# Placement of the router's slot-index tiles in SBUF (`slf`, `shi`, `slo`) and the layout of the regions they share

A Trainium2 kernel in raw Bass, reviewed for correctness before it was run.

## The reference

~~~python
import math
import jax
import jax.numpy as jnp
from jax import lax
import numpy as np
D_MODEL = 1024
BATCH = 1
SEQ = 1024
DEPTH = 1
HEAD_DIM = 64
NSA_HEADS = 8
NSA_KV_GROUPS = 2
CMP_BLOCK = 32
CMP_STRIDE = 16
CMP_HIDDEN = 256
SLC_BLOCK = 64
SLC_TOPK = 16
WINDOW = 512
FOX_HEADS = 4
DIFF_HEADS = 4
DIFF_QK_DIM = HEAD_DIM // 2
N_GROUPS = 4
EXPERTS_PER_GROUP = 8
N_EXPERTS = N_GROUPS * EXPERTS_PER_GROUP
TOPK_IN_GROUP = 2
D_EXPERT = 256
Q_BLOCK = 128
SLC_Q_BLOCK = 64
RMS_EPS = 1e-6
NEG_INF = -1e30
FORCE_SCORE = 1e4
NSA_Q = NSA_HEADS * HEAD_DIM
NSA_KV = NSA_KV_GROUPS * HEAD_DIM
NSA_GATE = NSA_HEADS * 3
FOX_W = FOX_HEADS * HEAD_DIM
DIFF_W = DIFF_HEADS * HEAD_DIM
MIX_WIDTH = NSA_Q + FOX_W + DIFF_W
IN_WIDTHS = (NSA_Q, NSA_KV, NSA_KV, NSA_KV, NSA_KV, NSA_KV, NSA_KV, NSA_GATE,
             FOX_W, FOX_W, FOX_W, FOX_HEADS, DIFF_W, DIFF_W, DIFF_W)
D_IN = sum(IN_WIDTHS)
kernel_name = "hybrid_nsa_fox_diff_hmoe"
def _rmsnorm(x, g):
    xf = x.astype(jnp.float32)
    y = xf * lax.rsqrt(jnp.mean(xf * xf, axis=-1, keepdims=True) + RMS_EPS)
    return (y * g.astype(jnp.float32)).astype(x.dtype)
def _masked_softmax(logits, mask):
    logits = jnp.where(mask, logits.astype(jnp.float32), NEG_INF)
    return jnp.where(mask, jax.nn.softmax(logits, axis=-1), 0.0)
def _alibi_slopes(n):
    return jnp.asarray(2.0 ** (-8.0 * np.arange(1, n + 1) / n), dtype=jnp.float32)
def _lambda_init(layer):
    return 0.8 - 0.6 * math.exp(-0.3 * layer)
def _nsa_mixer(q, kc, vc, ks, vs, kw, vw, gate_logits,
               cmp_k_pe, cmp_k_w1, cmp_k_w2, cmp_v_pe, cmp_v_w1, cmp_v_w2):
    B, T, _ = q.shape
    G, HG, HD = NSA_KV_GROUPS, NSA_HEADS // NSA_KV_GROUPS, HEAD_DIM
    scale = HD ** -0.5
    slopes = _alibi_slopes(NSA_HEADS).reshape(G, HG)[:, :, None, None]
    qh = q.reshape(B, T, G, HG, HD).transpose(0, 2, 3, 1, 4)
    def kvh(a):
        return a.reshape(B, T, G, HD).transpose(0, 2, 1, 3)
    kc, vc, ks, vs, kw, vw = (kvh(a) for a in (kc, vc, ks, vs, kw, vw))
    pos = jnp.arange(T)
    n_cmp = (T - CMP_BLOCK) // CMP_STRIDE + 1
    tok = np.arange(n_cmp)[:, None] * CMP_STRIDE + np.arange(CMP_BLOCK)[None, :]
    def compress(a, pe, w1, w2):
        blk = (a[:, :, tok, :] + pe).reshape(B, G, n_cmp, CMP_BLOCK * HD)
        return jax.nn.gelu(blk @ w1) @ w2
    k_cmp = compress(kc, cmp_k_pe, cmp_k_w1, cmp_k_w2)
    v_cmp = compress(vc, cmp_v_pe, cmp_v_w1, cmp_v_w2)
    cmp_end = jnp.arange(n_cmp) * CMP_STRIDE + CMP_BLOCK - 1
    dist_c = (pos[:, None] - cmp_end[None, :]).astype(jnp.float32)
    s_cmp = jnp.einsum('bghtd,bgcd->bghtc', qh, k_cmp) * scale - slopes * dist_c
    p_cmp = _masked_softmax(s_cmp, dist_c >= 0)
    o_cmp = jnp.einsum('bghtc,bgcd->bghtd', p_cmp.astype(v_cmp.dtype), v_cmp)
    n_sel = T // SLC_BLOCK
    top_n = min(SLC_TOPK, n_sel)
    c_start = np.arange(n_cmp) * CMP_STRIDE
    s_start = np.arange(n_sel) * SLC_BLOCK
    overlap = np.clip(np.minimum(c_start[:, None] + CMP_BLOCK, s_start[None, :] + SLC_BLOCK)
                      - np.maximum(c_start[:, None], s_start[None, :]), 0, None) / CMP_BLOCK
    overlap = jnp.asarray(overlap, dtype=jnp.float32)
    imp = jnp.einsum('bghtc,cj->bgtj', p_cmp, overlap)
    cur = pos // SLC_BLOCK
    j = jnp.arange(n_sel)
    valid = j[None, :] <= cur[:, None]
    forced = (j[None, :] == 0) | (j[None, :] == cur[:, None]) | (j[None, :] == cur[:, None] - 1)
    imp = jnp.where(valid, jnp.where(forced, FORCE_SCORE, imp), NEG_INF)
    _, sel_idx = lax.top_k(imp, top_n)
    ks_b = ks.reshape(B, G, n_sel, SLC_BLOCK, HD)
    vs_b = vs.reshape(B, G, n_sel, SLC_BLOCK, HD)
    nq = T // SLC_Q_BLOCK
    q_chunks = qh.reshape(B, G, HG, nq, SLC_Q_BLOCK, HD).transpose(3, 0, 1, 2, 4, 5)
    idx_chunks = sel_idx.reshape(B, G, nq, SLC_Q_BLOCK, top_n).transpose(2, 0, 1, 3, 4)
    pos_chunks = pos.reshape(nq, SLC_Q_BLOCK)
    b_ix = jnp.arange(B)[:, None, None, None]
    g_ix = jnp.arange(G)[None, :, None, None]
    n_keys = top_n * SLC_BLOCK
    def slc_block(args):
        qc, ic, pc = args
        k_sel = ks_b[b_ix, g_ix, ic].reshape(B, G, SLC_Q_BLOCK, n_keys, HD)
        v_sel = vs_b[b_ix, g_ix, ic].reshape(B, G, SLC_Q_BLOCK, n_keys, HD)
        kpos = (ic[..., None] * SLC_BLOCK + jnp.arange(SLC_BLOCK)).reshape(B, G, SLC_Q_BLOCK, n_keys)
        dist = (pc[:, None] - kpos).astype(jnp.float32)[:, :, None]
        s = jnp.einsum('bghqd,bgqkd->bghqk', qc, k_sel) * scale - slopes * dist
        p = _masked_softmax(s, dist >= 0)
        return jnp.einsum('bghqk,bgqkd->bghqd', p.astype(v_sel.dtype), v_sel)
    o_slc = lax.map(slc_block, (q_chunks, idx_chunks, pos_chunks))
    o_slc = o_slc.transpose(1, 2, 3, 0, 4, 5).reshape(B, G, HG, T, HD)
    nb = T // Q_BLOCK
    span = WINDOW + Q_BLOCK
    kw_p = jnp.pad(kw, ((0, 0), (0, 0), (WINDOW, 0), (0, 0)))
    vw_p = jnp.pad(vw, ((0, 0), (0, 0), (WINDOW, 0), (0, 0)))
    q_blocks = qh.reshape(B, G, HG, nb, Q_BLOCK, HD).transpose(3, 0, 1, 2, 4, 5)
    def win_block(args):
        qb, i = args
        start = i * Q_BLOCK
        kb = lax.dynamic_slice_in_dim(kw_p, start, span, axis=2)
        vb = lax.dynamic_slice_in_dim(vw_p, start, span, axis=2)
        qpos = start + jnp.arange(Q_BLOCK)
        kpos = start - WINDOW + jnp.arange(span)
        dist = (qpos[:, None] - kpos[None, :]).astype(jnp.float32)
        mask = (dist >= 0) & (dist < WINDOW) & (kpos[None, :] >= 0)
        s = jnp.einsum('bghqd,bgkd->bghqk', qb, kb) * scale - slopes * dist
        p = _masked_softmax(s, mask)
        return jnp.einsum('bghqk,bgkd->bghqd', p.astype(vb.dtype), vb)
    o_win = lax.map(win_block, (q_blocks, jnp.arange(nb)))
    o_win = o_win.transpose(1, 2, 3, 0, 4, 5).reshape(B, G, HG, T, HD)
    gates = jax.nn.sigmoid(gate_logits).reshape(B, T, G, HG, 3).transpose(0, 2, 3, 1, 4)
    o = gates[..., 0:1] * o_cmp + gates[..., 1:2] * o_slc + gates[..., 2:3] * o_win
    return o.transpose(0, 3, 1, 2, 4).reshape(B, T, NSA_Q)
def _fox_mixer(q, k, v, f_logit):
    B, T, _ = q.shape
    H, HD = FOX_HEADS, HEAD_DIM
    scale = HD ** -0.5
    qh = q.reshape(B, T, H, HD).transpose(0, 2, 1, 3)
    kh = k.reshape(B, T, H, HD).transpose(0, 2, 1, 3)
    vh = v.reshape(B, T, H, HD).transpose(0, 2, 1, 3)
    log_f = jax.nn.log_sigmoid(f_logit.astype(jnp.float32)).transpose(0, 2, 1)
    cum = jnp.cumsum(log_f, axis=-1)
    nb = T // Q_BLOCK
    q_blocks = qh.reshape(B, H, nb, Q_BLOCK, HD).transpose(2, 0, 1, 3, 4)
    c_blocks = cum.reshape(B, H, nb, Q_BLOCK).transpose(2, 0, 1, 3)
    pos_blocks = jnp.arange(T).reshape(nb, Q_BLOCK)
    kpos = jnp.arange(T)
    def blk(args):
        qb, cb, pb = args
        s = jnp.einsum('bhqd,bhkd->bhqk', qb, kh) * scale + (cb[..., None] - cum[:, :, None, :])
        p = _masked_softmax(s, pb[:, None] >= kpos[None, :])
        return jnp.einsum('bhqk,bhkd->bhqd', p.astype(vh.dtype), vh)
    o = lax.map(blk, (q_blocks, c_blocks, pos_blocks))
    return o.transpose(1, 0, 3, 2, 4).reshape(B, T, FOX_W)
def _diff_mixer(q, k, v, lam, subln, lambda_init):
    B, T, _ = q.shape
    H, d, HD = DIFF_HEADS, DIFF_QK_DIM, HEAD_DIM
    scale = d ** -0.5
    qh = q.reshape(B, T, H, 2, d).transpose(0, 2, 3, 1, 4)
    kh = k.reshape(B, T, H, 2, d).transpose(0, 2, 3, 1, 4)
    vh = v.reshape(B, T, H, HD).transpose(0, 2, 1, 3)
    lam_f = lam.astype(jnp.float32)
    lam_full = jnp.exp(jnp.sum(lam_f[0] * lam_f[1])) - jnp.exp(jnp.sum(lam_f[2] * lam_f[3])) + lambda_init
    slopes = _alibi_slopes(H)[:, None, None, None]
    nb = T // Q_BLOCK
    q_blocks = qh.reshape(B, H, 2, nb, Q_BLOCK, d).transpose(3, 0, 1, 2, 4, 5)
    pos_blocks = jnp.arange(T).reshape(nb, Q_BLOCK)
    kpos = jnp.arange(T)
    def blk(args):
        qb, pb = args
        dist = (pb[:, None] - kpos[None, :]).astype(jnp.float32)
        s = jnp.einsum('bhiqd,bhikd->bhiqk', qb, kh) * scale - slopes * dist
        p = _masked_softmax(s, dist >= 0)
        attn = p[:, :, 0] - lam_full * p[:, :, 1]
        return jnp.einsum('bhqk,bhkd->bhqd', attn.astype(vh.dtype), vh)
    o = lax.map(blk, (q_blocks, pos_blocks))
    o = o.transpose(1, 0, 3, 2, 4).reshape(B, T, H, HD)
    o = _rmsnorm(o, subln) * (1.0 - lambda_init)
    return o.reshape(B, T, DIFF_W)
def _hier_moe(h, w_grp, b_grp, w_exp, b_exp, w_e_gate, w_e_up, w_e_down):
    B, T, D = h.shape
    hf = h.reshape(B * T, D)
    n = hf.shape[0]
    rows = jnp.arange(n)
    grp_logits = (hf @ w_grp).astype(jnp.float32) + b_grp.astype(jnp.float32)
    grp_prob = jax.nn.softmax(grp_logits, axis=-1)
    grp = jnp.argmax(grp_logits, axis=-1)
    grp_gate = grp_prob[rows, grp][:, None]
    exp_logits = ((hf @ w_exp).astype(jnp.float32) + b_exp.astype(jnp.float32)).reshape(n, N_GROUPS, EXPERTS_PER_GROUP)
    in_grp = exp_logits[rows, grp]
    top_val, top_idx = lax.top_k(in_grp, TOPK_IN_GROUP)
    w_top = jax.nn.softmax(top_val, axis=-1) * grp_gate
    eid = grp[:, None] * EXPERTS_PER_GROUP + top_idx
    gate = jnp.sum(jax.nn.one_hot(eid, N_EXPERTS, dtype=jnp.float32) * w_top[..., None], axis=1)
    gate = gate.astype(hf.dtype)
    out = jnp.zeros_like(hf)
    for e in range(N_EXPERTS):
        a = hf @ w_e_gate[e]
        u = hf @ w_e_up[e]
        out = out + (jax.nn.silu(a) * u * gate[:, e:e + 1]) @ w_e_down[e]
    return out.reshape(B, T, D)
def setup_inputs(seed: int = 0) -> dict:
    key = jax.random.key(seed)
    ks = jax.random.split(key, 24)
    L, D = DEPTH, D_MODEL
    def nrm(k, shape, fan_in):
        return jax.random.normal(k, shape, jnp.float32) * fan_in ** -0.5
    def small(k, shape, s):
        return s * jax.random.normal(k, shape, jnp.float32)
    return {
        'x': jax.random.normal(ks[0], (BATCH, SEQ, D), jnp.float32),
        'norm_attn': 1.0 + small(ks[1], (L, D), 0.02),
        'w_in': nrm(ks[2], (L, D, D_IN), D),
        'b_gate': small(ks[3], (L, NSA_GATE), 0.02),
        'b_fgt': 2.0 + 2.0 * jax.random.uniform(ks[4], (L, FOX_HEADS), jnp.float32),
        'cmp_k_pe': small(ks[5], (L, CMP_BLOCK, HEAD_DIM), 0.1),
        'cmp_k_w1': nrm(ks[6], (L, CMP_BLOCK * HEAD_DIM, CMP_HIDDEN), CMP_BLOCK * HEAD_DIM),
        'cmp_k_w2': nrm(ks[7], (L, CMP_HIDDEN, HEAD_DIM), CMP_HIDDEN),
        'cmp_v_pe': small(ks[8], (L, CMP_BLOCK, HEAD_DIM), 0.1),
        'cmp_v_w1': nrm(ks[9], (L, CMP_BLOCK * HEAD_DIM, CMP_HIDDEN), CMP_BLOCK * HEAD_DIM),
        'cmp_v_w2': nrm(ks[10], (L, CMP_HIDDEN, HEAD_DIM), CMP_HIDDEN),
        'diff_lambda': small(ks[11], (L, 4, DIFF_QK_DIM), 0.1),
        'diff_subln': 1.0 + small(ks[12], (L, HEAD_DIM), 0.02),
        'w_out': nrm(ks[13], (L, MIX_WIDTH, D), MIX_WIDTH),
        'norm_ffn': 1.0 + small(ks[14], (L, D), 0.02),
        'w_grp': nrm(ks[15], (L, D, N_GROUPS), D),
        'b_grp': small(ks[16], (L, N_GROUPS), 0.01),
        'w_exp': nrm(ks[17], (L, D, N_EXPERTS), D),
        'b_exp': small(ks[18], (L, N_EXPERTS), 0.01),
        'w_e_gate': nrm(ks[19], (L, N_EXPERTS, D, D_EXPERT), D),
        'w_e_up': nrm(ks[20], (L, N_EXPERTS, D, D_EXPERT), D),
        'w_e_down': nrm(ks[21], (L, N_EXPERTS, D_EXPERT, D), D_EXPERT),
        'norm_final': 1.0 + small(ks[22], (D,), 0.02),
    }
def reference(x, norm_attn, w_in, b_gate, b_fgt, cmp_k_pe, cmp_k_w1, cmp_k_w2,
              cmp_v_pe, cmp_v_w1, cmp_v_w2, diff_lambda, diff_subln, w_out,
              norm_ffn, w_grp, b_grp, w_exp, b_exp, w_e_gate, w_e_up, w_e_down,
              norm_final):
    splits = [int(s) for s in np.cumsum(IN_WIDTHS)[:-1]]
    for l in range(DEPTH):
        h = _rmsnorm(x, norm_attn[l])
        proj = h @ w_in[l]
        (nsa_q, kc, vc, ks_, vs_, kw, vw, nsa_g,
         fq, fk, fv, ff, dq, dk, dv) = jnp.split(proj, splits, axis=-1)
        o_a = _nsa_mixer(nsa_q, kc, vc, ks_, vs_, kw, vw, nsa_g + b_gate[l],
                         cmp_k_pe[l], cmp_k_w1[l], cmp_k_w2[l],
                         cmp_v_pe[l], cmp_v_w1[l], cmp_v_w2[l])
        o_b = _fox_mixer(fq, fk, fv, ff + b_fgt[l])
        o_c = _diff_mixer(dq, dk, dv, diff_lambda[l], diff_subln[l], _lambda_init(l))
        x = x + jnp.concatenate([o_a, o_b, o_c], axis=-1) @ w_out[l]
        x = x + _hier_moe(_rmsnorm(x, norm_ffn[l]), w_grp[l], b_grp[l], w_exp[l], b_exp[l],
                          w_e_gate[l], w_e_up[l], w_e_down[l])
    return _rmsnorm(x, norm_final)
_drawn_inputs = setup_inputs
def setup_inputs(seed=0):
    import zlib
    import numpy as np
    out = dict(_drawn_inputs(seed))
    spreads = {}
    factors = {'b_gate': 26.283,
     'cmp_k_pe': 25.965,
     'diff_subln': 3.643,
     'b_grp': 19.354,
     'b_exp': 11.136,
     'norm_final': 7.982,
     'b_fgt': 3.186,
     'cmp_v_pe': 3.623,
     'norm_ffn': 3.685}
    for name, (base, spread) in spreads.items():
        noise = np.random.default_rng([zlib.crc32(name.encode()), seed]).standard_normal(out[name].shape)
        drawn = base * np.exp(spread * noise) if base else spread * noise
        out[name] = jnp.asarray(drawn.astype(out[name].dtype))
    for name, factor in factors.items():
        out[name] = (out[name] * factor).astype(out[name].dtype)
    return out
~~~

## The kernel before

This version failed with a data race:

~~~text
RaceCondition: Single-core race (core 0)
READ(shi_149) without proper synchronization with prior op WRITE(wgu4_182) that updates we_in4 to 16, but this READ only waited on we_in4 >= 0. The prior op is SDMA packets on HWDGE queue of SP (qSPDynamicHW) engines 0,1,2,3,4,5,6,7,8,9,10,11,12,13,14,15 (#340 on engine 0).
Prior Instruction I-774 :  SP DMACopy wait:S[dve_did]>=160 out=[dt.float32@wgu4_182_set:[[4096, 128], [1, 4096]]] in=[dt.float32@in_wgu_set+2097152:[[4096, 128], [1, 4096]]] queue=qSPDynamicHW mode=Copy oob_is_err=True cce_op=AluOpType.bypass single_packet=False ant_dge_precooked=True  update:S[we_in4]+=16
Current Instruction I-6617 : DVE TensorScalarPtr out=[dt.float32@lm_202_set:[[16, 128], [1, 16]]] in=[dt.float32@shi_149_set:[[16, 128], [1, 16]], 7] op0=AluOpType.is_equal reverse0=False op1=AluOpType.bypass reverse1=False apply_transpose=False is_tensor_scalar_addr=False is_scalar_tensor_tensor=False is_tensor_tensor_scan=False negate_second_output=False  update:S[dve_did]++1
~~~

Parts that the change does not touch are left out, as marked.

~~~python
import numpy as np
import concourse.bass as bass
from concourse import mybir
from contextlib import ExitStack
SEQ, D = 1024, 1024
P = 128
NT = SEQ // P
KC = D // P
HD = 64
VW = HD + 1
NSA_H, FOX_H, DIFF_H = 8, 4, 4
NCMP = 63
EPS = 1e-6
NEG, FLOOR = -1e30, -1e28
LAM_INIT = 0.8 - 0.6
NE, DE = 32, 256
CAP = 96
MAX_OVF = 2 * SEQ // (CAP + 1)
SURE = 2
NB = NE + SURE
RING = 5
NTHR = (SEQ - 1) // CAP
NTILES = NE + MAX_OVF
FINAL = tuple(range(7, NE, 8))
TILE = tuple(e for e in range(NE) if e not in FINAL) + tuple(range(NE, NB)) + FINAL
EARLY = NB - len(FINAL)
YROWS = NB * CAP
ZROWS = (len(FINAL) + MAX_OVF - SURE) * CAP
SKIP = 2.0 ** 16
OCOLS = MAX_OVF + MAX_OVF % 2
ROUT = 36
NGL = 28
WN = (384, 412)
GELU = 2 * (2 / np.pi) ** 0.5
MIN_ARG = -87.0
ROUND = 1.5 * 2.0 ** 23
G_KC, G_QN, G_QF, G_KS, G_KW, G_KF, G_QD, G_KD = 0, 2, 6, 8, 9, 10, 12, 14
_CW = [("ident", P), ("scale", 16), ("eps", 1), ("dist", SEQ), ("distw", 640), ("distc", 512), ("tri", P), ("tris", P),
# ... lines 39 to 44 left out
CONSTS = _o
SMALL = COL["eps"][1]
# ... lines 47 to 70 left out
class Plan:
    LEAD, DEEP = 6, 1
    def __init__(self):
        self.units = []
        for h in range(NSA_H):
            self.units += [Unit("X", h), Unit("C", h), Unit("Y", h)]
        self.units += [Unit("F", h) for h in range(FOX_H)]
        self.units += [Unit("D", h, u) for h in range(DIFF_H) for u in range(2)]
        self.full = [x for x in self.units if x.kind != "C"]
        slot = 0
        self.m_at, self.tp_at, self.s_at, self.out_at = {}, {}, {}, {}
        early = self.units[:2]
        for n, x in enumerate(self.units):
            x.n, x.slot = n, slot
            if x not in early:
                for k in range(len(x.m)):
                    at_ = k // 4 if n == 2 else slot - self.LEAD + k // 3
                    self.m_at.setdefault(at_, []).append((x, k))
                self.tp_at.setdefault(at_ + 1, []).append(x)
            for k, (c, *_) in enumerate(x.s):
                self.s_at.setdefault(slot + k // 3, []).append((x, k))
                if k + 1 == len(x.s) or x.s[k + 1][0] != c:
                    if x.kind != "C" or k == 1:
                        self.out_at.setdefault(slot + k // 3 + self.DEEP + 1, []).append((x, c))
            slot += (len(x.s) + 2) // 3
        for f, x in enumerate(self.full):
            x.set = (f - 1) % 3 if f else 3
        for x in self.units:
            if x.kind == "C":
                x.set = self.units[x.n - 1].set
        self.end = slot + self.DEEP + 2
        early[0].m_use, early[0].tp_use = list(range(12)), 12
        early[1].m_use, early[1].tp_use = [13], 14
        use, piece, cuts = 15, 0, 0
        for t in range(self.end):
            for x, k in self.m_at.get(t, ()):
                x.m_use = [*(x.m_use if k else []), use]
                use += 1
            for x in self.tp_at.get(t, ()):
                x.tp_use = use
                use += 1
            for x, k in self.s_at.get(t, ()):
                x.s_no = [*(x.s_no if k else []), piece]
                piece += 1
                cuts += x.masked(k) is not None
                x.cuts = [*(x.cuts if k else []), cuts]
        self.pieces, batch = piece, 0
        for x in self.units:
            x.batch = {x.s[0][0]: batch, 1 - x.s[0][0]: batch + 1}
            batch += 2
        self.batches = batch
        self.bank, self.before, last = {}, {}, {}
        for n in range(use):
            self.bank[n] = (4, 6)[n % 2] if n < 15 else (4, 5, 3)[n % 3]
            self.before[n] = last.get(self.bank[n])
            last[self.bank[n]] = n
        self.sum_at, self.sum_no, self.sq_at, sums = {}, {}, {}, 0
        for t in range(self.end):
            for x, c in self.out_at.get(t, ()):
                if x.kind in "CY" or x.kind == "D" and x.u == 1 and x.head < DIFF_H - 1:
                    for step in range({"C": 2, "Y": 1, "D": 3}[x.kind]):
                        self.sum_at.setdefault(t + step * (x.kind == "D"), []).append((x, c, step))
                    if x.kind == "D":
                        self.sq_at.setdefault(t + 3, []).append((x.head, c))
        self.sums_by = {-2: 0, -1: 0}
        for t in range(self.end):
            for x, c, step in self.sum_at.get(t, ()):
                sums += 1
                self.sum_no[x, c, step] = sums
            self.sums_by[t] = sums
        self.diff0 = next(x.slot for x in self.units if x.kind == "D")
class Count:
    def __init__(self, start=0):
        self.base, self.i, self.per, self.k = start, 0, 0, 0
    def loop(self, i, per):
        self.i, self.per, self.k = i, per, 0
    def done(self, trips):
        assert self.k == self.per, (self.k, self.per)
        self.base += trips * self.per
        self.i, self.per, self.k = 0, 0, 0
    def settle(self):
        self.base, self.k = self.base + self.k, 0
    def at(self, k):
        return self.base + k if isinstance(self.i, int) else self.i * self.per + (self.base + k)
    def next(self):
        self.k += 1
        return self.at(self.k)
def program(nc, a, out):
    f32, f32r = mybir.dt.float32, mybir.dt.float32r
    u32, i32 = mybir.dt.uint32, mybir.dt.int32
    ALU, ACT, AX = mybir.AluOpType, mybir.ActivationFunctionType, mybir.AxisListType
    ts = bass.ts
    ctx = ExitStack()
    with ctx:
        BASE = 16512
        def at(name, shape, dt, off):
            return nc.alloc_sbuf_tensor_at(name, shape, dt, offset=BASE + off)
        place = [0]
        def small(name, shape, dt=f32):
            n = 4
            for s in shape[1:]:
                n *= s
            t = at(name, shape, dt, place[0])
            place[0] += (n + 31) // 32 * 32
            return t
        cst = small("cst", [P, CONSTS])
        def C(n, lo=0, hi=None):
            s, e = COL[n]
            return cst[:, s + lo:(e if hi is None else s + hi)]
        ident = C("ident")
        ones = small("ones", [P, P])
        gbias = small("gbias", [P, NGL])
        rbias = small("rbias", [P, ROUT])
        subln = small("subln", [P, HD])
        lam4 = small("lam4", [P, 4, 32])
        GL = small("GL", [P, NT, NGL])
        G24 = small("G24", [P, 24, NT])
        cum = small("cum", [P, NT, 4])
        ssq = small("ssq", [P, 40])
        rstd, nv, nz = (small(n, [P, 40]) for n in ("rstd", "nv", "nz"))
        mx = small("mx", [P, 3, 2, NT])
        sh = small("sh", [P, 3, NT])
        ncum = small("ncum", [P, NT, 4])
        r4 = small("r4", [P, 8])
        nlam = small("nlam", [P, 4])
        LG = small("LG", [P, NT, ROUT])
        w12 = small("w12", [P, 2, NT])
        slot = small("slot", [P, 2, NT], u32)
        ids = small("ids", [P, NTILES + 1], u32)
        idc = small("idc", [P, 1], u32)
        info = small("info", [1, 1 + MAX_OVF], i32)
        tmpd = small("tmpd", [P, NT, 20])
        lf, lfb = small("lf", [P, NT, 4]), small("lfb", [P, NT, 4])
        kc1, kc2 = small("kc1", [P, 192], f32r), small("kc2", [P, 192], f32r)
        vcm = small("vcm", [HD, 2, VW])
        KB = 1024
        ZB = 21 * KB + 512
        assert place[0] <= ZB, place[0]
        ZC, ZD, ZE = ZB + 64 * KB, ZB + 89 * KB, ZB + 153 * KB
        END = 229344 - BASE
        hTh = at("hTh", [P, KC, SEQ], f32r, ZB)
        hTl = at("hTl", [P, KC, SEQ], f32r, ZB + 32 * KB)
        V = at("V", [P, 12, NT, VW], f32, ZC)
        wn = at("wn", [P, KC * WN[1]], f32, ZD)
        wnh = at("wnh", [P, KC * WN[1]], f32r, ZD + 13 * KB)
        wnl = at("wnl", [P, KC * WN[1]], f32r, ZD + 26 * KB)
        wst = at("wst", [P, 2, SEQ], f32, ZD + 39 * KB)
        wth = at("wth", [P, 2, SEQ], f32r, ZD + 47 * KB)
        wtl = at("wtl", [P, 2, SEQ], f32r, ZD + 55 * KB)
        thi = at("thi", [P, 2, SEQ], f32r, ZE)
        tlo = at("tlo", [P, 2, SEQ], f32r, ZE + 8 * KB)
        xt = at("xt", [P, NT, D], f32, ZE)
        gbc = at("gbc", [P, D], f32, ZD + 55 * KB)
        xn = at("xn", [P, 2, D], f32, ZD + 47 * KB)
        junk = at("junk", [P, D], f32, ZD + 59 * KB)
        w1 = at("w1", [P, 2, 16, 256], f32, ZD)
        w2k = at("w2k", [P, 2, P], f32, ZD + 32 * KB)
        w2v = at("w2v", [P, 2, HD], f32, ZD + 33 * KB)
        pe = at("pe", [P, 2, 16], f32, ZD + 34 * KB)
        ga = at("ga", [P, 256], f32, ZD + 35 * KB)
        gb = at("gb", [P, 256], f32, ZD + 36 * KB)
        gc = at("gc", [P, 256], f32, ZD + 37 * KB)
        hT2 = at("hT2", [P, 2, P], f32, ZD + 38 * KB)
        blk = at("blk", [P, 16, P], f32, ZE + 16 * KB)
        zh = at("zh", [P, SEQ], f32, ZE + 24 * KB)
        zl = at("zl", [P, SEQ], f32, ZE + 28 * KB)
        dg = at("dg", [P, 4, 512], f32, ZE + 24 * KB)
        SETS = (ZB, ZB + 16 * KB, ZB + 32 * KB, ZD + 16 * KB)
        Q1, Q2, K1, K2 = ([at(f"{n}{u}", [P, SEQ], f32r, o + 4 * KB * k) for u, o in enumerate(SETS)]
                          for k, n in enumerate(("q1_", "q2_", "k1_", "k2_")))
        junka, junkm = at("junka", [P, 512], f32, ZD + 32 * KB), at("junkm", [P, 2, 512], f32, ZB + 48 * KB)
        K1y = at("K1y", [P, SEQ], f32r, ZD + 34 * KB)
        oh = at("oh", [P, 2, NT, HD], f32, ZB + 52 * KB)
        tmp = at("tmp", [P, NT, HD], f32, ZB + 56 * KB)
        shra, shr = at("shra", [8, 2, P], f32r, ZD + 38 * KB), at("shr", [8, 3, P], f32r, ZB + 58 * KB)
        identr, trimr = (at(n, [P, P], f32r, ZB + 60 * KB + 512 * k) for k, n in enumerate(("identr", "trimr")))
        pt = at("pt", [P, 6, 512], f32, ZE + 12 * KB)
        maskc = at("maskc", [P, SEQ], f32r, ZE + 8 * KB)
        FX = at("FX", [P, FOX_H, SEQ], f32, ZD)
        od = at("od", [P, NT, DIFF_H, HD], f32, ZE)
        ot = at("ot", [P, 2, 6 * P], f32, ZE + 24 * KB)
        woh = at("woh", [P, KC, D], f32r, ZD)
        wol = at("wol", [P, KC, D], f32r, ZD + 32 * KB)
        wraw = at("wraw", [P, KC, D], f32, ZD + 32 * KB)
        oth = at("oth", [P, 2, KC, P], f32r, ZC)
        otl = at("otl", [P, 2, KC, P], f32r, ZC + 8 * KB)
        x2 = at("x2", [P, NT, D], f32, ZB)
        xr = at("xr", [P, 2, D], f32, ZB + 32 * KB)
        h2 = at("h2", [P, 2, D], f32, ZB + 40 * KB)
        h2T = at("h2T", [P, KC, P], f32, ZB + 48 * KB)
        wr = at("wr", [P, KC, ROUT], f32, ZB + 52 * KB)
        gf = at("gf", [P, D], f32, ZB + 54 * KB)
        junk2 = at("junk2", [P, D], f32, ZB + 58 * KB)
        _io = [0]
        def ri(name, shape, dt=f32):
            n = 4
            for s in shape[1:]:
                n *= s
            t = at(name, shape, dt, ZC + _io[0])
            _io[0] += (n + 31) // 32 * 32
            return t
        slf, shi, slo = (ri(n, [P, 2, NT]) for n in ("slf", "shi", "slo"))
        sel, oh_tok = ri("sel", [P, 2, NT, NE]), ri("oh_tok", [P, 2, NT, NE], f32r)
        cntb = ri("cntb", [P, NE])
        cmp7 = ri("cmp7", [P, NE, NTHR])
        vt = ri("vt", [P, 2, 16 + NE])
        eb = ri("eb", [P, NE])
        cj = ri("cj", [P, MAX_OVF, NE])
        ej = ri("ej", [P, 1 + MAX_OVF])
        in_tile = ri("in_tile", [P, 2, NT, OCOLS], f32r)
        assert _io[0] <= 16 * KB, _io[0]
        _io[0] = 16 * KB
        ra, rb, rc, el = (ri(n, [P, NT, NE]) for n in ("ra", "rb", "rc", "el"))
        onehot = ri("onehot", [P, 2, NT, NE])
        memb = ri("memb", [P, NT, NE], f32r)
        trisr, onesr = (ri(n, [P, P], f32r) for n in ("trisr", "onesr"))
        s8 = ri("s8", [P, 8, NT])
        g4a, g4b = ri("g4a", [P, NT, 4]), ri("g4b", [P, NT, 4])
        assert _io[0] <= 25 * KB, _io[0]
        in_row = at("in_row", [P, 2, NT, CAP], f32r, ZE + 24 * KB)
        XG = at("XG", [P, 2, D], f32, ZD + 48 * KB)
        YO = at("YO", [P, 2, D], f32, ZD + 56 * KB)
        XT = at("XT", [P, 2, KC, CAP], f32, ZB + 56 * KB)
        ge = at("ge", [P, 2 * CAP], f32, ZE + 24 * KB)
        gd = at("gd", [P, 2 * CAP], f32, ZE + 25 * KB)
        aT = at("aT", [P, 2, 2, CAP], f32, ZE + 26 * KB)
        wgu = [at(f"wgu{q}", [P, KC, 2 * DE], f32, o)
               for q, o in enumerate((ZE + 8 * KB, ZD, ZD + 24 * KB, ZB + 32 * KB, ZC))]
        wdn = [at(f"wdn{q}", [P, 2, D], f32, o)
               for q, o in enumerate((ZE, ZD + 16 * KB, ZD + 40 * KB, ZB + 48 * KB, ZC + 16 * KB))]
        zt = at("zt", [P, NT, D], f32, ZD)
        ye = [at(f"ye{b}", [P, D], f32, (ZC if b < 6 else ZE) + 4 * KB * (b % 6)) for b in range(12)]
        dead = (4 * COL["dist"][0] + 31) // 32 * 32
        gfin = at("gfin", [P, D], f32, dead)
        _do = [dead + 4 * D]
        def late(name, shape, dt=f32):
            n = 4
            for s in shape[1:]:
                n *= s
            t = at(name, shape, dt, _do[0])
            _do[0] += (n + 31) // 32 * 32
            assert _do[0] <= 4 * COL["distc"][1]
            return t
        lm, am, wa, wl, sf, zf, sd, eq, ew, es = (
            late(n, [P, 2, NT]) for n in ("lm", "am", "wa", "wl", "sf", "zf", "sd", "eq", "ew", "es"))
        wf, wd, zs, sj = (late(n, [P, NT]) for n in ("wf", "wd", "zs", "sj"))
        slot_a = late("slot_a", [P, 2, NT], u32)
        slot_f, slot_j = late("slot_f", [P, NT], u32), late("slot_j", [P, NT], u32)
        jt = late("jt", [P, 1])
        junk3 = at("junk3", [P, D], f32, ZB + 60 * KB)
        PS = ctx.enter_context(nc.psum_tensor("PS", [P, 8, 512], f32))
        T_d = nc.dram_tensor("T_d", [2, 16, P, SEQ], f32).ap()
        T_r = T_d.rearrange("a g p t -> a (g p) t")
        O_d = nc.dram_tensor("O_d", [SEQ, 6 * P], f32).ap()
        O_v = O_d.rearrange("(t p) c -> p t c", p=P)
        h2_d = nc.dram_tensor("h2_d", [SEQ, D], f32).ap()
        Y_d = nc.dram_tensor("Y_d", [YROWS, D], f32).ap()
        Z_d = nc.dram_tensor("Z_d", [ZROWS, D], f32).ap()
        def sem(n):
            return ctx.enter_context(nc.semaphore(n))
        const_in = sem("const_in")
        tab_in = sem("tab_in")
        gbc_in = sem("gbc_in")
        waited = sem("waited")
        rs_ln = sem("rs_ln")
        rs_guess = sem("rs_guess")
        rs_mid = sem("rs_mid")
        rs_done = sem("rs_done")
        dq_done = sem("dq_done")
        x_in = [sem(f"x_in{t}") for t in range(NT)]
        ss_done = sem("ss_done")
        xn_done = sem("xn_done")
        a_tr = sem("a_tr")
        a_hi = sem("a_hi")
        a_free = sem("a_free")
        wn_in = sem("wn_in")
        wn_hi = sem("wn_hi")
        wn_split = sem("wn_split")
        c_mm = sem("c_mm")
        c_free = sem("c_free")
        w_in = [sem(f"w_in{p}") for p in range(2)]
        b_whi = sem("b_whi")
        b_split = sem("b_split")
        b_mm = sem("b_mm")
        b_hi = sem("b_hi")
        b_free = sem("b_free")
        t_st = [sem(f"t_st{p}") for p in range(2)]
        dve_did = sem("dve_did")
        act_did = sem("act_did")
        pe_did = sem("pe_did")
        blk_zero = sem("blk_zero")
        w1_in = sem("w1_in")
        z_in = sem("z_in")
        ky_in = sem("ky_in")
        lx_in = sem("lx_in")
        ld_in = [sem(f"ld_in{u}") for u in range(4)]
        kc2_set = sem("kc2_set")
        aug_set = [sem(f"aug_set{u}") for u in range(4)]
        maskc_set = sem("maskc_set")
        trim_set = sem("trim_set")
        m_ready = sem("m_ready")
        mx_done = sem("mx_done")
        sh_ready = sem("sh_ready")
        row_in = [sem(f"row_in{u}") for u in range(3)]
        s_ready = sem("s_ready")
        p_ready = sem("p_ready")
        k_ready = sem("k_ready")
        pv_done = sem("pv_done")
        o_free = sem("o_free")
        oh_ready = sem("oh_ready")
        summed = sem("summed")
        oh_st = [sem(f"oh_st{p}") for p in range(2)]
        o_norm = sem("o_norm")
        link = sem("link")
        wo_in = sem("wo_in")
        wo_hi = sem("wo_hi")
        wo_lo = sem("wo_lo")
        o_in = [sem(f"o_in{p}") for p in range(2)]
        r_in = [sem(f"r_in{p}") for p in range(2)]
        g_tr = sem("g_tr")
        g_hi = sem("g_hi")
        g_lo = sem("g_lo")
        g_mm = sem("g_mm")
        x2_done = sem("x2_done")
        h_ss = sem("h_ss")
        h_xg = sem("h_xg")
        h_xn = sem("h_xn")
        h_tr = sem("h_tr")
        h_ev = sem("h_ev")
        h_mm = sem("h_mm")
        h_lg = sem("h_lg")
        router_in = sem("router_in")
        h_st = [sem(f"h_st{p}") for p in range(2)]
        we_in = [sem(f"we_in{q}") for q in range(RING)]
        xg_zero = sem("xg_zero")
        xg_in = [sem(f"xg_in{p}") for p in range(2)]
        m_tr = sem("m_tr")
        m_x0 = sem("m_x0")
        m_x1 = sem("m_x1")
        m_gu = sem("m_gu")
        m_cl = sem("m_cl")
        m_e = sem("m_e")
        m_act = sem("m_act")
        m_dn = sem("m_dn")
        m_y0 = sem("m_y0")
        m_y1 = sem("m_y1")
        y_st = [sem(f"y_st{p}") for p in range(2)]
        ovf_pe = sem("ovf_pe")
        ovf_act = sem("ovf_act")
        ovf_dve = sem("ovf_dve")
        ovf_pool = sem("ovf_pool")
        ovf_w = sem("ovf_w")
        ovf_x = sem("ovf_x")
        ovf_y = sem("ovf_y")
        ovf_g = sem("ovf_g")
        ovf_add = sem("ovf_add")
        ye_in = [sem(f"ye_in{b}") for b in range(12)]
        e_add = sem("e_add")
        k_in = [sem(f"k_in{t}") for t in range(NT)]
        k_acc = sem("k_acc")
        k_ss = sem("k_ss")
        k_out = sem("k_out")
        gfin_in = sem("gfin_in")
        k_st = sem("k_st")
        PLAN = Plan()
        SLOTS = range(PLAN.end)
        LAST = max(PLAN.s_at) + PLAN.DEEP
        M_BANK, O_BANK = PLAN.bank, (6, 7)
        RS_D, RS_H, RS_K = 4, 5, 13
        ROUTES = ((0, 4, "0"), (4, 6, "1"), (6, 8, "2"))
        A_BATCH = ((0, 1), (1, 1), (2, 2), (4, 4))
        K_BATCH = ((0, 3), (3, 3), (6, 2))
        class Events:
            def __init__(self, s, names):
                self.s, self.names, self.n = s, names, 0
            def of(self, name):
                return self.names.index(name) + 1
            def did(self, name, ins, eng=None):
                assert self.names[self.n] == name, (self.names[self.n], name)
                self.n += 1
                ins.then_inc(self.s, 1)
                if eng is not None:
                    eng.wait_ge(self.s, self.n)
        blk_d, gelu_d = ["z0", "b0", "z1", "b1"], ["q", "u", "uc", "d1", "r", "h"]
        DV = Events(dve_did, ["sub", "gl", "gc", "nz", "az", "u", "dm", "rd", "er", "g1", "g24", "gcv", "le", "mn", "lf"]
                    + [f"lb{t}" for t in range(NT)] + ["lamp0", "lamp1", "nlam", "cum"]
                    + [n + "k" for n in blk_d + gelu_d] + [n + "v" for n in blk_d] + ["dg0"]
                    + [n + "v" for n in gelu_d] + ["dg1", "dg2", "kc2k", "dg3", "dg4", "dg5", "dg6", "dg7"]
                    + [n + b for b in "012" for n in ("gm", "ge1", "ge2", "gx", "g1h", "gpen", "el", "m1", "q1", "q1i",
                                                      "i1", "o1", "rb", "m2", "q2", "q2i", "i2", "o2", "memb")]
                    + ["gs", "md", "tok0", "tok1", "sr", "r0", "in_row0", "in_row1", "ids", "vz", "cntb", "cmp", "v"]
                    + [f"s{k}" for k in (1, 2, 4, 8, 16)]
                    + ["exc", "eb", "ge", "geb", "rae", "rs", "p1", "sl", "r", "slot", "shf", "shi", "slo",
                       "in_tile", "in_tok0", "in_tok1", "ov_row0", "ov_row1", "gsum", "den0", "den", "w1", "w2",
                       "cj", "ej", "ejc", "nov", "info", "ids_ov"]
                    + [f"lm{e}" for e in FINAL] + ["am", "wa", "wl", "wf", "sf", "sa", "slot_a", "zf", "zb", "zl", "zs",
                                                   "slot_f", "sd", "jt"])
        AC = Events(act_did, ["eg", "ef", "ln", "lam", "sqk", "exk", "hTk", "sqv", "exv", "fx0", "c1k", "hTv",
                              "fx1", "fx2", "c1v", "fx3", "fx4", "fx5", "fx6", "fx7", "trisr", "onesr",
                              "rge", "re2"])
        PEV = Events(pe_did, ["cum", "hk", "trk", "hv", "fx0", "ok", "trv", "fx1", "fx2", "ov", "fx3", "fx4", "fx5",
                              "fx6", "fx7", "rank", "cnt", "idt", "ido"])
        def flat(b, n=2):
            return PS[:, b:b + n, :].rearrange("p b c -> p (b c)")
        def apart(eng):
            eng.sem_inc(waited, 1)
        block = ctx.enter_context(nc.Block())
        @block.sync
        def _(sp_):
            sp_.dma_start(xt[:, 0, :], a["x"][0:P, :]).then_inc(x_in[0], 16)
            sp_.dma_start(cst[:, 0:SMALL], a["consts"][:, 0:SMALL]).then_inc(const_in, 16)
            sp_.dma_start(gbc[:], a["g_attn"]).then_inc(gbc_in, 16)
            for t in range(1, NT):
                sp_.dma_start(xt[:, t, :], a["x"][t * P:(t + 1) * P, :]).then_inc(x_in[t], 16)
                if t == 1:
                    sp_.dma_start(wn[:, 0:KC * WN[0]], a["wn0"]).then_inc(wn_in, 16)
            sp_.dma_start(wst[:, 0, :], a["wt"][0]).then_inc(w_in[0], 16)
            sp_.dma_start(wst[:, 1, :], a["wt"][1]).then_inc(w_in[1], 16)
            sp_.dma_start(cst[:, SMALL:CONSTS], a["consts"][:, SMALL:CONSTS]).then_inc(tab_in, 16)
            sp_.dma_start(gbias[:], a["gbias"]).then_inc(tab_in, 16)
            sp_.dma_start(rbias[:], a["rbias"]).then_inc(tab_in, 16)
            sp_.dma_start(subln[:], a["subln"]).then_inc(tab_in, 16)
            sp_.dma_start(lam4[:], a["lam"].rearrange("p (a b) -> p a b", a=4)).then_inc(tab_in, 16)
            sp_.wait_ge(wn_split, 2)
            sp_.dma_start(wn[:, 0:KC * WN[1]], a["wn1"]).then_inc(wn_in, 16)
            def store_t(g, p):
                sp_.wait_ge(b_free, 4 + 2 * g + 2)
                sp_.dma_start(T_d[0, g], thi[:, p, :].bitcast(f32)).then_inc(t_st[p], 16)
                sp_.dma_start(T_d[1, g], tlo[:, p, :].bitcast(f32)).then_inc(t_st[p], 16)
            def pair_of_groups(j):
                for p in range(2):
                    sp_.wait_ge(b_split, 2 * j + (p + 1))
                    sp_.dma_start(wst[:, p, :], a["wt"][2 * j + (p + 2)]).then_inc(w_in[p], 16)
                    store_t(2 * j + p, p)
            def load_z(kv, g):
                for part, z in enumerate((zh, zl)):
                    src = T_d[part, G_KC + kv, g * HD:(g + 1) * HD, :]
                    sp_.dma_start(z[0:HD, :], src).then_inc(z_in, 16)
                    sp_.dma_start(z[HD:P, 0:SEQ - 1], src[:, 1:SEQ]).then_inc(z_in, 16)
            pair_of_groups(0)
            sp_.wait_ge(c_free, 4 + 16)
            sp_.dma_start(w2k[:, :, 0:HD], a["w2k"].rearrange("p (c n) -> p c n", c=2)).then_inc(w1_in, 16)
            sp_.dma_start(w2k[:, :, HD:P], a["w2k"].rearrange("p (c n) -> p c n", c=2)).then_inc(w1_in, 16)
            sp_.dma_start(w2v[:], a["w2v"].rearrange("p (c n) -> p c n", c=2)).then_inc(w1_in, 16)
            sp_.dma_start(pe[:], a["pe"].rearrange("p (v c) -> p v c", v=2)).then_inc(w1_in, 16)
            for kv in range(2):
                sp_.dma_start(w1[:, kv], a["w1"][kv].rearrange("p (c n) -> p c n", c=16)).then_inc(w1_in, 16)
# ... lines 518 to 1059 left out
        def _(dve):
            V_ = nc.vector
# ... lines 1062 to 1116 left out
            D_ = lambda n, ins: DV.did(n, ins, dve)
# ... lines 1118 to 1208 left out
            def maxima(x, k):
# ... lines 1210 to 1223 left out
                L = nk * P
# ... lines 1225 to 1436 left out
            tt("sr", sel[:], rank.unsqueeze(1).broadcast_to([P, 2, NT, NE]), onehot[:], ALU.mult)
            red("r0", slf[:], sel[:], ALU.add)
            for k in range(2):
                tt(f"in_row{k}", in_row[:, k], bc(slf[:, k], CAP), C("iota").unsqueeze(1).broadcast_to([P, NT, CAP]),
                   ALU.is_equal)
            dve.wait_ge(pe_did, PEV.of("idt"))
# ... lines 1443 to 1463 left out
            tt("sl", sel[:], ra[:].unsqueeze(1).broadcast_to([P, 2, NT, NE]), onehot[:], ALU.mult)
            red("r", slf[:], sel[:], ALU.add)
            D_("slot", V_.tensor_scalar(out=slot[:], in0=slf[:], scalar1=(CAP - 1) / 2, scalar2=None, op0=ALU.add))
            D_("shf", V_.tensor_scalar(out=shi[:], in0=slf[:], scalar1=1.0 / CAP, scalar2=ROUND, op0=ALU.mult,
                                       op1=ALU.add))
            D_("shi", V_.tensor_scalar(out=shi[:], in0=shi[:], scalar1=-ROUND, scalar2=None, op0=ALU.add))
            D_("slo", V_.scalar_tensor_tensor(out=slo[:], in0=shi[:], scalar=-float(CAP), in1=slf[:],
                                              op0=ALU.mult, op1=ALU.add))
            def overflow_ids():
                kt = lambda x, w: x.rearrange("p k t -> p (k t)").unsqueeze(2).broadcast_to([P, 2 * NT, w])
                tt("in_tile", in_tile[:].rearrange("p k t n -> p (k t) n"), kt(shi[:], OCOLS),
                   C("ocol").unsqueeze(1).broadcast_to([P, 2 * NT, OCOLS]), ALU.is_equal)
                for k in range(2):
                    tt(f"in_tok{k}", in_tile[:, k], in_tile[:, k].bitcast(f32), bc(C("tok"), OCOLS), ALU.mult)
                for k in range(2):
                    tt(f"ov_row{k}", in_row[:, k], bc(slo[:, k], CAP),
                       C("rows").unsqueeze(1).broadcast_to([P, NT, CAP]), ALU.is_equal)
                dve.wait_ge(act_did, AC.of("re2"))
# ... lines 1482 to 1521 left out
            def last_rows():
                for e in FINAL:
                    if e == FINAL[0]:
                        ins = V_.tensor_scalar(out=lm[:], in0=shi[:], scalar1=float(e), scalar2=None, op0=ALU.is_equal)
                    else:
                        ins = V_.scalar_tensor_tensor(out=lm[:], in0=shi[:], scalar=float(e), in1=lm[:],
                                                      op0=ALU.is_equal, op1=ALU.add)
                    D_(f"lm{e}", ins)
                D_("am", V_.scalar_tensor_tensor(out=am[:], in0=shi[:], scalar=float(NB - 1), in1=lm[:], op0=ALU.is_le,
                                                 op1=ALU.subtract))
                tt("wa", wa[:], am[:], w12[:], ALU.mult)
                tt("wl", wl[:], lm[:], w12[:], ALU.mult)
                tt("wf", wf[:], wl[:, 0], wl[:, 1], ALU.add)
                D_("sf", V_.tensor_scalar(out=sf[:], in0=slf[:], scalar1=(CAP - 1) / 2 - SKIP, scalar2=None,
                                          op0=ALU.add))
                tt("sa", am[:], am[:], sf[:], ALU.mult)
                D_("slot_a", V_.tensor_scalar(out=slot_a[:], in0=am[:], scalar1=SKIP, scalar2=None, op0=ALU.add))
                D_("zf", V_.scalar_tensor_tensor(out=zf[:], in0=shi[:], scalar=-CAP * 7 / 8, in1=sf[:], op0=ALU.mult,
                                                 op1=ALU.add))
                D_("zb", V_.tensor_scalar(out=zf[:], in0=zf[:], scalar1=-CAP * 7 / 8, scalar2=None, op0=ALU.add))
# ... lines 1542 to 1570 left out
            with dve.Fori(0, MAX_OVF - SURE) as j:
                with dve.If(j < n_ovf):
# ... lines 1573 to 1589 left out
                    dve.wait_ge(ovf_add, 15 * j + 1)
                    V_.tensor_scalar(out=eq[:], in0=shi[:], scalar1=jt[:, 0:1], scalar2=None, op0=ALU.is_equal)\
                      .then_inc(ovf_add, 1)
                    dve.wait_ge(ovf_add, 15 * j + 2)
# ... lines 1594 to 2005 left out
_WIDTHS = (512, 128, 128, 128, 128, 128, 128, 24, 256, 256, 256, 4, 256, 256, 256)
_NAMES = ("q", "kc", "vc", "ks", "vs", "kw", "vw", "gate", "fq", "fk", "fv", "ff", "dq", "dk", "dv")
# ... lines 2008 to 2079 left out
def kernel(**inputs):
# ... lines 2081 to 2084 left out
    a = {k: nc.dram_tensor("in_" + k, v.shape, mybir.dt.from_np(v.dtype), kind="ExternalInput").ap()
         for k, v in arrays.items()}
    out = nc.dram_tensor("out_0", (SEQ, D), mybir.dt.float32, kind="ExternalOutput").ap()
# ... lines 2088 to 2091 left out
~~~

## The change

The fifth weight buffer of the MoE ring, `wgu4`, occupies the region at `ZC` that held the router's scratch tiles, while `slf` and `shi` are still needed afterwards to build the final row indices and to serve the overflow loop. The change gives these two tiles a home in the part of the constant table that is dead after attention, beside the other late router tiles. `slo`, which is finished before the weights arrive, stays in the scratch region and the rest of that region moves down. No instruction, semaphore or count changes.

~~~diff
--- before.py
+++ after.py
@@ -268,9 +268,9 @@
                 n *= s
             t = at(name, shape, dt, ZC + _io[0])
             _io[0] += (n + 31) // 32 * 32
             return t
-        slf, shi, slo = (ri(n, [P, 2, NT]) for n in ("slf", "shi", "slo"))
+        slo = ri("slo", [P, 2, NT])
         sel, oh_tok = ri("sel", [P, 2, NT, NE]), ri("oh_tok", [P, 2, NT, NE], f32r)
         cntb = ri("cntb", [P, NE])
         cmp7 = ri("cmp7", [P, NE, NTHR])
         vt = ri("vt", [P, 2, 16 + NE])
@@ -313,8 +313,9 @@
             return t
         lm, am, wa, wl, sf, zf, sd, eq, ew, es = (
             late(n, [P, 2, NT]) for n in ("lm", "am", "wa", "wl", "sf", "zf", "sd", "eq", "ew", "es"))
         wf, wd, zs, sj = (late(n, [P, NT]) for n in ("wf", "wd", "zs", "sj"))
+        slf, shi = late("slf", [P, 2, NT]), late("shi", [P, 2, NT])
         slot_a = late("slot_a", [P, 2, NT], u32)
         slot_f, slot_j = late("slot_f", [P, NT], u32), late("slot_j", [P, NT], u32)
         jt = late("jt", [P, 1])
         junk3 = at("junk3", [P, D], f32, ZB + 60 * KB)
~~~

## The check

The check is the build for the chip, then a run in the instruction-level simulator with its race detector on. The run must end, and the outputs must be finite and agree with the reference within bounds. The ways it can end:

A. it passes
B. a data race: two accesses to the same memory (SBUF, PSUM or DRAM) that nothing orders, a PSUM bank conflict among them
C. a semaphore race: a wait that different increments can meet, or an increment or clear that is not ordered with a wait and can change what the wait sees
D. deadlock or hang: instructions wait on each other for ever, whether the build finds the cycle, the simulator stops, or the run times out
E. NaN or inf turns up in an output or on the way
F. wrong values: finite, but they differ from the reference by more than the check allows
G. a read of memory that was never written or still holds another tile's data, or an access out of bounds
H. the build refuses the kernel: no space, an operand or instruction that the hardware rules do not allow, or a check of the builder such as low-precision accumulation
I. the chip stops the program with an error

## The review, before the run

**The reported race.** The load of `wgu4` waits for `dve_did>=160`. Counting the names in `DV`: the first group ends at 15, `lb7` is 23, `cum` 27, `gelu_d` k 37, `dg7` 56. The three router batches of 19 end at 113. Then `r0` is 119, `shi` 143, `slo` 144, `ov_row1` 149, `ids_ov` 160 and `lm7` 161. So the load is released exactly after `ids_ov`, and `last_rows` starts one event later. Any ZC tile read from event 161 on is exposed.

**Reads from 161 on.** In the visible code, `lm`, `am` and `zf` read `shi`, `sf` reads `slf`, and the overflow loop reads `in0=shi[:]`. All other operands are `late` tiles or `w12`, which is a `small` tile. `slo` is last seen in `ov_row0/1` (148, 149), before the release. `in_tile` and `oh_tok` are PE operands for `ido` and `idt`; `ids` follows a wait for `idt`, and `ids_ov` should follow `ido` likewise. The hidden steps `zl`, `zs`, `slot_f`, `sd`, `jt` can be formed from `zf`, `lm`, `sf` and constants. The 15 increments per overflow trip fit one `jt` step, `eq`, five derived values and eight adds, with no need for `slo`.

**New address.** `cst` sits at offset 0. `COL["dist"][0]` is 128+16+1 = 145, so `dead` is 580 rounded up to 608. `gfin` takes 608 to 4704. Ten 64-byte tiles reach 5344 and four 32-byte tiles reach 5472. `slf` is at 5472 and `shi` at 5536 to 5600. `distw` covers bytes 4676 to 7236, so both lie inside it and clear of `gfin`. The assert against `distc`'s end, 9284, holds with kilobytes to spare. `iota`, `tok`, `rows` and `ocol` are not among the columns overwritten.

**Is `distw` dead at the new, earlier first write?** This is the new hazard: `slf` is now written at `r0` (119), whereas the `late` tiles were first written at 161. `r0` needs `rank`, which needs the router logits of all eight token tiles. Those need `x2`, hence the output projection over every head, hence all attention units. Whichever engine reads the distance table, its reads precede `r0` through that chain. The table's own load is counted on `tab_in`, which DVE must have met for its earlier constants.

**Same-engine order.** The visible accesses to `slf` and `shi` are DVE's. Each visible `D_` step waits on `dve_did` after its instruction, so read-after-write is covered; the Trainium skill's "VectorE: DVE Perf Modes" says pipeline order alone would not be enough.

**Scratch layout.** `sel`, `oh_tok` and the tiles after them move down by 128 bytes, stay 32-byte aligned and stay under 16 KB. The second group restarts at 16 KB. The first group still aliases `oth`/`otl`, as before, and is written after the projection.

**Numerics.** `slf` is the row minus 47.5, so dividing by 96 and rounding gives the tile. FINAL experts lie in four different groups, so `wf` and `zs` have at most one nonzero term per token. `zf` maps expert 7+8i to block i exactly.

**Ring against gathers.** The 34 tiles over five buffers put tile 29 in ring 4 and the FINAL tiles in rings 0 to 3. Gathers into `ye[0..5]` over `wgu4`/`wdn4` need tile 29's stored rows, so they follow its matmuls. `ye[6..11]` lie over ring 0, used by tile 30, and need their own hidden wait.

**Least trust.** The report stopped at `lm7`, so it vouches for nothing after it: `ye[6..11]`, `zt` over rings 1 and 2, and the overflow weights. The visible lines give no specific fault there.

Chances: A 0.66, B 0.17, C 0.03, D 0.04, E 0.02, F 0.04, G 0.02, H 0.01, I 0.01.

Forecast: A

## The result

The version passed the check.

## Why

**The earlier run fixes the cause.** The version before failed at one pair of accesses. The DMA into `wgu4_182` was released by `wait:S[dve_did]>=160`, and the DVE then read `shi_149` having "only waited on we_in4 >= 0". The order of names in `DV` makes event 160 `ids_ov` and event 161 `lm7`. The reading instruction has `op1=AluOpType.bypass`, which is the form used for `FINAL[0]`, so it is `lm7`. The only edit since then moves `slf`, `shi` and `slo`, and shifts the tiles allocated after them by 128 bytes, and the version now passes.

**Why the tiles collided.** `wgu4` is placed at `ZC` and is 8 × 512 × 4 bytes, or 16 KB per partition. The old `ri` allocation put `slf` at `ZC`, `shi` at `ZC+64` and `slo` at `ZC+128`, all inside it. The wait at 160 protects every DVE read of scratch up to `ids_ov` and no DVE read after it.

**Why both tiles had to leave.** `last_rows` reads `shi` from event 161. It reads `slf` at `sf`, event 169 by the same count. Moving `shi` alone would have left `in0=slf[:]` exposed to the same load (not run). Raising the load's wait to the end of `last_rows` would not have covered `V_.tensor_scalar(out=eq[:], in0=shi[:], scalar1=jt[:, 0:1]`, which reads `shi` again in the overflow loop (not run).

**Why `slo` may stay.** Its last printed reads are `ov_row0` and `ov_row1`, events 148 and 149, before the release at 160.

**Why the new place is free.** `COL["dist"][0]` is 145, so `dead` is 608 and `gfin` ends at 4704. Ten tiles of 64 bytes and four of 32 bytes follow. `slf` therefore lies at 5472–5536 and `shi` at 5536–5600, inside the bytes of `distw` (4676–7236). They share no bytes with `gfin` or another `late` tile, and the `assert` on `distc`'s end (9284) holds. Had `slf` been put over `iota`, which `in_row0` and `in_row1` read right after `r0`, the comparison would have had a wrong operand (not run).

**Why the earlier first write is safe.** Moving `slf` brings the first printed DVE write to a `late` tile forward from event 161 to `r0`, event 119. `distw` must have been read for the last time by then. `r0` follows `sr`, which uses `rank`; the rank follows the routing of all eight token tiles, and that follows the output projection over all heads. The run with the race detector on found no unordered pair there.

**Same-engine reads.** The `D_` steps pass `dve` to `DV.did`, whose `eng.wait_ge(self.s, self.n)` makes each `D_` result complete before the next step reads it; the helper `red`, which writes `slf`, is not printed.

**What stays open.** The lines that read `distw` are not printed, so the chain above is an argument and only the run confirms it. Nothing shows how many of the 19 trips of `dve.Fori(0, MAX_OVF - SURE)` entered `dve.If(j < n_ovf)`. The read of `shi` in that loop may or may not have been exercised.

## On a chip

The change adds no instruction, and the printed lines show no reliance on timing: accesses at the new addresses are ordered by the printed `dve_did` waits and, by the argument above, by the router's dependence on the finished attention, so the printed code gives no reason for a different order on a chip. The Trainium skill's "VectorE: DVE Perf Modes" says consecutive DVE instructions are not safe for read-after-write without a semaphore, and the printed `D_` steps have one. No run on a chip is shown.

## The review in hindsight

The forecast was right. The deciding step was to turn the reported wait into a named event: counting `DV` to show that 160 is `ids_ov` and 161 is `lm7`. That gave a plain test for every tile in the scratch region, whether it is read from 161 on, and the printed readers answered it: `shi` and `slf` yes, `slo` no.

The second useful step was to see what the move itself made new. The review did not stop at "the old overlap is gone". It noted that `slf` is now written at `r0` (119) over `distw`, while the `late` tiles had first been written at 161, and it closed that through `rank` back to the attention units. It also worked the byte addresses out against `gfin` and `distc`.

The places it trusted least, `ye[6..11]`, `zt` and the overflow weights, were left alone by the change and lie mostly in lines left out above. Since the earlier run stopped at its first race, it was fair to hold back some chance for them.

## What to carry to other kernels

When a counted wait releases a load over scratch memory, turn the count into the name of an event and list every tile of that scratch which any engine may still read or write after it, loops further on included; each such tile needs another home or a later release. When a tile moves into memory called dead, find its new first write, not that of its neighbours there, and show that the load of the old contents and their last read, on every engine, are ordered before it. Work out the byte range against each neighbour. A race report names one pair, so check the other tiles under the same overwrite too.
